# A change to a kernel

A Trainium2 kernel in raw Bass. Each change is traced through the code before it is run; then its result is given, and at the end why.

## The inputs

From the reference program:

~~~python
D_MODEL = 2048
BATCH = 1
SEQ = 256
DEPTH = 1
DEC_BATCH = 8
DEC_SEQ = 4
PAST_LEN = 2048
PAGE_SIZE = 128
GDN_HEADS = 8
GDN_DK = 128
GDN_DV = 128
GDN_CONV = 4
MLSTM_HEADS = 8
MLSTM_DK = 128
MLSTM_DV = 128
D_FF = 5632
FFN_CONV = 3
CHUNK = 64
EPS = 1e-6
GDN_QK = GDN_HEADS * GDN_DK
GDN_V = GDN_HEADS * GDN_DV
GDN_QKV = 2 * GDN_QK + GDN_V
ML_QK = MLSTM_HEADS * MLSTM_DK
ML_V = MLSTM_HEADS * MLSTM_DV
ML_QKV = 2 * ML_QK + ML_V
IN_SIZES = (GDN_QKV, GDN_V, GDN_HEADS, GDN_HEADS, ML_QKV, MLSTM_HEADS, MLSTM_HEADS, ML_V, D_MODEL, D_MODEL)
IN_COLS = sum(IN_SIZES)
kernel_name = 'hybrid_gdn_mlstm_convffn_step'
~~~

The reference program's inputs, by name, type and shape:

~~~text
x_prompt: float32 [1, 256, 2048]
x_sample: float32 [8, 4, 2048]
state_gdn_conv: float32 [1, 8, 3, 3072]
state_gdn_S: float32 [1, 8, 8, 128, 128]
state_ml_C: float32 [1, 8, 8, 128, 128]
state_ml_n: float32 [1, 8, 8, 128]
state_ml_m: float32 [1, 8, 8]
state_ffn_conv: float32 [1, 8, 2, 11264]
norm_mix_w: float32 [1, 2048]
w_in: float32 [1, 2048, 12320]
gdn_conv_w: float32 [1, 4, 3072]
gdn_A_log: float32 [1, 8]
gdn_dt_bias: float32 [1, 8]
gdn_norm_w: float32 [1, 128]
w_branch_a: float32 [1, 1024, 2048]
ml_b_i: float32 [1, 8]
ml_b_f: float32 [1, 8]
w_branch_b: float32 [1, 1024, 2048]
w_out: float32 [1, 2048, 2048]
norm_ffn_w: float32 [1, 2048]
w_up: float32 [1, 2048, 11264]
ffn_conv_w: float32 [1, 3, 11264]
w_down: float32 [1, 5632, 2048]
norm_final_w: float32 [2048]
~~~

## The kernel

This version passes the check below. Parts that the changes do not touch are left out, as marked.

~~~python
import itertools
import concourse.bass as bass
from concourse import mybir
from concourse.alu_op_type import AluOpType as ALU
from contextlib import ExitStack
P = 128
F32 = mybir.dt.float32
F32R = mybir.dt.float32r
ACT = mybir.ActivationFunctionType
EPS = 1e-6
NEG = -1e30
SIG_MIN = -40.0
# ... lines 13 to 21 left out
class Steps:
    def __init__(self, sem, names):
        self.sem, self.names, self.at = sem, names.split(), 0
        assert len(set(self.names)) == len(self.names)
    def done(self, name):
        assert self.names[self.at % len(self.names)] == name, (name, self.names[self.at % len(self.names)])
        self.at += 1
        return self.sem, 1
    def after(self, name, r=0):
        return self.sem, r * len(self.names) + self.names.index(name) + 1
    def before(self, r):
        return self.sem, r * len(self.names)
# ... lines 34 to 43 left out
def build(nc, a, o):
    D = a["w_in"].shape[1]
    KT = D // P
    TP = a["x_prompt"].shape[1]
    NB, L = a["x_sample"].shape[0], a["x_sample"].shape[1]
    TS = NB * L
    T = TP + TS
    CH = 128
    NCH = TP // CH
    H = a["state_gdn_S"].shape[2]
# ... lines 54 to 71 left out
    TB = T * 4
    NG = 512
# ... lines 74 to 88 left out
    g_gate, g_branch, g_out, g_ffn = 16, 24, 32, 36
# ... lines 90 to 95 left out
    with ctx:
# ... lines 97 to 123 left out
        whi = nc.alloc_sbuf_tensor_at("w_hi", [P, 4, 4, P], F32R, offset=b_hi)
        wlo = nc.alloc_sbuf_tensor_at("w_lo", [P, 4, 4, P], F32R, offset=b_lo)
# ... lines 126 to 133 left out
        gates = tiles("gates", b_gq, 2 * KT)
        mix_hi, mix_lo = tiles("mix_hi", b_h, KT, F32R), tiles("mix_lo", b_h + KT * TB, KT, F32R)
        mix_a, mix_b = tiles("mix_a", b_zm + 3 * H * TB, 4), tiles("mix_b", b_zm + (3 * H + 4) * TB, 4)
# ... lines 137 to 149 left out
        yts, rs = e2.put("y_s_tiles", [P, 4, TS]), e2.put("rstd", [P, 3])
# ... lines 151 to 206 left out
        for par, reg in enumerate((sx, sy)):
# ... lines 208 to 211 left out
            ec = reg.put(f"eg_last_{par}", [P, NCH + NB])
# ... lines 213 to 220 left out
        S, rr = sy.put("S", [P, P]), sy.put("resid", [P, P])
# ... lines 222 to 230 left out
        ss = sy.put("S_sample", [P, NB, P])
# ... lines 232 to 249 left out
        cs = [s8.put(f"C_sample{i}", [P, NB, P]) for i in range(2)]
        cts_at = s8.at
        cts = s8.put("Ct_sample", [P, NB, P])
# ... lines 253 to 263 left out
        n_out = s10.put("n_rows_out", [NB * H, 2, P])
# ... lines 265 to 269 left out
        ps = ctx.enter_context(nc.psum_tensor("products", [P, 4, NG], F32))
        pm = ctx.enter_context(nc.psum_tensor("mixer", [P, 4, NG], F32))
        bo, bw, bu = pm[:, 3], ps[:, 2], ps[:, 3]
        S_BANKS = (bu, bw, pm[:, 1], bo)
        def sem(name):
            return ctx.enter_context(nc.semaphore(name))
        landed = [sem(f"unit_landed_{s}") for s in range(4)]
        hi_ready, lo_ready = sem("block_hi_ready"), sem("block_lo_ready")
        blocks, bank_free = sem("blocks_multiplied"), sem("bank_free")
# ... lines 279 to 290 left out
        st_d = Steps(sem("start_dve"), "nw " + " ".join(f"lo{f}" for f in range(KT))
# ... lines 292 to 295 left out
        prep_a = Steps(sem("prep_act"), "c0 c1 c2 lr si1 si2 sz sqh d1 d2 rn1 rn2 kg0 kg1 kg2 psb1s "
                       + " ".join(f"psb{l}" for l in LEVELS) + " psb6")
        prep_d = Steps(sem("prep_dve"), " ".join(f"cv{t}{j}" for j in range(1, GC) for t in range(3))
                       + " sql d0 d1 d2 bd1 bd2 k q ke qe bv0 bv1 bv2 at1 at2 n0a n0b xt0 xt0s x0 x0s pt1 pt2 n1a n1b n2 xx1s xx1 xt1s xt1 "
                       + " ".join(f"n{l + 1} xx{l} xt{l}" for l in LEVELS[1:-1]) + " xx5 xt5a xt5b xx6a xx6b")
# ... lines 301 to 307 stand in the diff
        md_ = Steps(sem("mlstm_dve"), "so D0 D0b D1 Ds pt1 pt2 qw prs prm sum dl0 dl1 C0 np ns ns2 mx rc h ho cs1 cs2 cs3 cs4 lo")
        mp = Steps(sem("mlstm_pool"), "kv4 km cs")
        mt = Steps(sem("mlstm_pe"), "ktr vtr kq ct0 ct1 num ns cq den so cp C")
        gate_a = Steps(sem("gates_act"), "expA abs exp ln beta eG er4 er wi emt fw sw")
        gate_d = Steps(sem("gates_dve"), "smr lin mi sp g G gl1 gl2 colsA colsB colsE nbA nbB lf b c mm1 mm2 bl1 bl2 ml1 ml2 "
# ... lines 313 to 327 left out
        up_d = Steps(sem("up_dve"), "og " + " ".join(f"g{m} gc{m}a gc{m}b" for m in range(4)) + " ov "
                     + " ".join(f"v{m} vc{m}a vc{m}b ac{m}a ac{m}b lo{m}" for m in range(4)))
# ... lines 330 to 335 left out
        fin_p = Steps(sem("final_pool"), " ".join(f"sq{f} add{f}" for f in range(KT - 1)) + " s4")
        y_t = Steps(sem("y_pe"), " ".join(f"t{f}" for f in range(KT - 1)) + " sum sums t15")
        y_a = Steps(sem("y_act"), "w0 ws0 " + " ".join(f"w{f} ws{f} r{f - 1}" + (" rs%d" % (f // 4 - 1) if f % 4 == 0 else "") for f in range(1, KT - 1))
                    + " r14 q qs ln exp lns exps s10 s11")
        y_d = Steps(sem("y_dve"), "w15 ws15 s00a s00b r15 rs3 s01 ss")
        Y_PARTS = [slice(0, NG), slice(NG, D // 2), slice(0, D // 2), slice(D // 2, D)]
        def seqs(ap, step, lo, hi):
            return ap.rearrange("p (b s) -> p b s", s=step)[:, :, lo:hi]
        def seqs3(ap, step, lo, hi):
            return ap.rearrange("p t (b s) -> p t b s", s=step)[:, :, :, lo:hi]
        def spaced(ap, step):
            return bass.AP(tensor=ap.tensor, offset=ap.offset, ap=list(ap.ap)[:-1] + [[step, NB], [1, L]])
        def own(t):
            ap = t[:]
            return bass.AP(tensor=ap.tensor, offset=ap.offset, ap=[ap.ap[0], [TS + L, NB], [1, L]])
        def own_kq(s):
            ap = kqs[:]
            return bass.AP(tensor=ap.tensor, offset=ap.offset + 2 * L * s, ap=[ap.ap[0], [2 * TS, NB // 2], [TS + L, 2], [1, L]])
        def of_chunks(ap):
            return ap.rearrange("p (c t) -> p c t", c=NCH)
        def one(t, i):
            return t[:, bass.ds(i, 1)].rearrange("p a t -> p (a t)")
# ... lines 358 to 384 left out
        def _(sp):
# ... lines 386 to 433 left out
            sp.wait_ge(*md_.before(H))
            sp.wait_ge(cs_out, 32 * H)
            sp.wait_ge(*mt.before(H))
            sp.wait_ge(*ma.before(H))
# ... lines 438 to 491 left out
        def split_hi(q, n, ring, tail=False, then=0, first=False, slots=4):
# ... lines 493 to 497 left out
            nc.scalar.activation(ring_slot(whi, whi2, n, ring), raw[:, s % slots, 4 * j:4 * j + 4], ACT.Copy).then_inc(hi_ready, 1)
        def split_lo(q, n, ring, tail=False, then=0, first=False, slots=4):
# ... lines 500 to 503 left out
            nc.vector.tensor_tensor(ring_slot(wlo, wlo2, n, ring), raw[:, s % slots, 4 * j:4 * j + 4],
                                    ring_slot(whi, whi2, n, ring).bitcast(F32), ALU.subtract).then_inc(lo_ready, 1)
# ... lines 506 to 533 left out
        def _(pool):
# ... lines 535 to 596 left out
            def prepare(h):
                x4, kq, xx, ec, g = *handed[h % 2][:2], *handed[h % 2][-2:], gq[h % 2]
# ... lines 599 to 609 left out
                if h >= 2:
                    pool.wait_ge(*scan_d.before(h - 1))
                    pool.wait_ge(*scan_p.before(h - 1))
                pool.tensor_copy(ec[:, 0:NCH].unsqueeze(2), seqs(grow[:, 1, 0:TP], CH, CH - 1, CH)).then_inc(*prep_p.done("ec1"))
                pool.tensor_copy(ec[:, NCH:].unsqueeze(2), seqs(grow[:, 1, TP:T], L, L - 1, L)).then_inc(*prep_p.done("ec2"))
# ... lines 615 to 620 left out
                if h:
                    pool.wait_ge(*scan_t.after("ksS", h - 1))
# ... lines 623 to 628 left out
                if h >= 2:
                    pool.wait_ge(*scan_t.before(h - 1))
# ... lines 631 to 633 left out
            def scan(h):
                yield 12
                pool.wait_ge(*scan_a.after("vn_s", h))
                if h:
                    pool.wait_ge(*scan_t.before(h))
                else:
                    for steps in (gate_d, gate_a, gate_t):
                        pool.wait_ge(*steps.before(1))
# ... lines 642 to 648 stand in the diff
            def mlstm(i):
                yield -2
                if i:
                    pool.wait_ge(*mt.after("vtr", i - 1))
                else:
                    for steps in (prep_d, prep_a, prep_t, scan_d, scan_a, scan_t):
# ... lines 655 to 663 left out
                pool.wait_ge(*ma.after("kw2", i))
# ... lines 665 to 668 left out
                pool.tensor_tensor(c[:], c[:], mrow[:, 2 * T + TS:].unsqueeze(2).to_broadcast([P, NB, P]),
# ... lines 670 to 675 left out
            pool.wait_ge(*md_.before(H))
# ... lines 677 to 680 left out
            def add_square(steps, tile, r, names, y_done):
# ... lines 682 to 685 left out
                pool.tensor_tensor(ssq[:], ssq[:], sqt[:], ALU.add).then_inc(*steps.done(names[1]))
                pool.wait_ge(*steps.after(names[1], r))
            with pool.Fori(0, 4) as i:
                for m in range(4):
                    add_square(ot_p, bass.ds(4 * i + m, 1), i, (f"s{m}", f"a{m}"), freed(i + g_out, m))
# ... lines 691 to 722 left out
        def _(act):
# ... lines 724 to 726 left out
            for f in range(KT):
# ... lines 728 to 730 left out
                if f % 4 == 3 and f < 15:
                    act.wait_ge(first_in[f // 4], 16)
                    nc.scalar.activation(whi[:, f // 4], raw[:, 0, f - 3:f + 1], ACT.Copy).then_inc(hi_ready, 1)
# ... lines 734 to 792 left out
            def prepare(h):
                x4, kq, qe, ke, pt, kg, bv, xx, ec = handed[h % 2]
# ... lines 795 to 837 left out
                if h >= 2:
                    act.wait_ge(*scan_t.before(h - 1))
# ... lines 840 to 857 left out
            def scan_begins(h):
                yield 0
                act.wait_ge(*scan_t.after("T0", h))
                nc.scalar.activation(vn[0][:], bw[:, 0:P], ACT.Copy).then_inc(*scan_a.done("vn0"))
            def scan(h):
                yield 1
                act.wait_ge(ss_out, 32 * h)
                act.dma_start(ss[:], a["state_gdn_S"][0][:, h].rearrange("b k v -> k b v")).then_inc(ss_in, 16)
                yield 5
                act.wait_ge(*scan_t.after("T1", h))
                nc.scalar.activation(vn[1][:], bw[:, 2 * P:3 * P], ACT.Copy).then_inc(*scan_a.done("vn1"))
                yield 6
                act.wait_ge(*scan_t.after("ksS", h))
                nc.scalar.activation(kqS[:], bu[:, 2 * P:3 * P], ACT.Copy).then_inc(*scan_a.done("ks_s"))
                yield 11
                act.wait_ge(*scan_t.after("TS", h))
                nc.scalar.activation(vn_s[:], bu[:, 3 * P:], ACT.Copy).then_inc(*scan_a.done("vn_s"))
                yield 14
                act.wait_ge(*scan_t.after("oS", h))
                act.wait_ge(*scan_d.before(h))
                nc.scalar.activation(sqo[:], bo[:, 0:T], ACT.Square).then_inc(*scan_a.done("sqo"))
                act.wait_ge(*scan_a.after("sqo", h))
                nc.scalar.activation(sqo_hi[:], sqo[:], ACT.Copy).then_inc(*scan_a.done("sqh"))
# ... lines 881 to 890 stand in the diff
                        act.wait_ge(*steps.before(1))
# ... lines 892 to 899 stand in the diff
                act.dma_start(cs[i % 2][:], a["state_ml_C"][0][:, i].rearrange("b v k -> v b k")).then_inc(cs_in, 16)
            def rows_load(i):
                act.dma_start(mrow[:], to_all(m_scr, i, MR)).then_inc(mrow_in, 16)
            def mlstm_first():
                yield 0
                for steps in (prep_d, prep_a, prep_p, prep_t, scan_d, scan_a, scan_p, scan_t):
# ... lines 906 to 911 left out
            def mlstm(i):
                yield 0
                act.wait_ge(*md_.after("Ds", i))
                nc.scalar.activation(md[:, 0:TP + P], md[:, 0:TP + P], ACT.Exp).then_inc(*ma.done("d1"))
                nc.scalar.activation(md[0:TS, TP + P:], md[0:TS, TP + P:], ACT.Exp).then_inc(*ma.done("d2"))
# ... lines 917 to 919 left out
                for c in range(3):
                    nc.scalar.activation(kw[:, c], pm[:, 0, c * P:(c + 1) * P], ACT.Copy, scale=cols[:, 4, c, i:i + 1]).then_inc(*ma.done(f"kw{c}"))
                act.wait_ge(*mt.after("vtr", i))
                nc.scalar.activation(vt[:, :, 0:P], pm[:, 1, 0:3 * P].rearrange("p (c n) -> p c n", c=3), ACT.Copy).then_inc(*ma.done("v0"))
                yield 2
                for half, bank in enumerate((pm[:, 3], bw)):
                    act.wait_ge(*mt.after(f"ct{half}", i))
                    nc.scalar.activation(cts[:, 4 * half:4 * half + 4].rearrange("p b k -> p (b k)"), bank,
                                         ACT.Copy).then_inc(*ma.done(f"ct{half}"))
                yield 3
                act.wait_ge(*md_.after("sum", i))
                nc.scalar.activation(den_hi[:, 0:P], mpt[:, 0:P], ACT.Copy).then_inc(*ma.done("dh0"))
                nc.scalar.activation(den_hi[:, P:T], den_in, ACT.Copy).then_inc(*ma.done("dh1"))
                act.wait_ge(*md_.after("so", i))
                nc.scalar.activation(so[:], so[:], ACT.Exp, scale=-1.0).then_inc(*ma.done("so1"))
                act.wait_ge(*ma.after("so1", i))
                nc.scalar.activation(so[:], so[:], ACT.Ln, bias=1.0).then_inc(*ma.done("so2"))
                act.wait_ge(*ma.after("so2", i))
                nc.scalar.activation(so[:], so[:], ACT.Exp, scale=-1.0).then_inc(*ma.done("so3"))
                yield 5
                act.wait_ge(*mt.after("cq", i))
                nc.scalar.activation(cq4[:], pm[:, 2, 0:P], ACT.Copy).then_inc(*ma.done("cq"))
# ... lines 942 to 946 left out
                act.wait_ge(*md_.before(i))
                nc.scalar.activation(dn[:], pm[:, 1, 0:T], ACT.Abs).then_inc(*ma.done("abs"))
                yield 7
                act.wait_ge(*mt.after("cp", i))
                nc.scalar.activation(cout[:], bu[:, 2 * P:3 * P], ACT.Copy).then_inc(*ma.done("cp"))
                yield 9
                if i + 1 < H:
                    act.wait_ge(*md_.after("mx", i))
                    act.wait_ge(*mp.after("cs", i))
                    rows_load(i + 1)
                act.wait_ge(*md_.after("ho", i))
                nc.scalar.activation(one(mh_hi, i), mh[:], ACT.Copy).then_inc(*ma.done("hi"))
                yield 11
                act.wait_ge(*ma.after("cp", i))
                act.dma_start(o["p_C"][0, 0][i], cout[:]).then_inc(cs_out, 16)
                act.wait_ge(*md_.after("cs4", i))
# ... lines 963 to 969 left out
            act.wait_ge(*md_.before(H))
# ... lines 971 to 974 left out
            with act.Fori(0, 4) as i:
                def sig(name, tile):
                    nc.scalar.activation(one(gates, tile), one(gates, tile), ACT.Sigmoid).then_inc(*br_a.done(name))
# ... lines 978 to 982 left out
                def upper(h):
                    for m in (2 * h, 2 * h + 1):
                        act.wait_ge(*br_d.after(f"s{m}", i))
                        nc.scalar.activation(one(mix_hi, 4 * i + m), mix_b[:, m], ACT.Copy).then_inc(*br_a.done(f"hi{m}"))
# ... lines 987 to 989 left out
            with act.Fori(0, 4) as i:
                def residual():
                    act.wait_ge(*ot_t.after("xs", i))
                    nc.scalar.activation(x2[:, bass.ds(4 * i, 4), TP:T], in_four(pm[:, 3, T:T + P]), ACT.Copy).then_inc(*ox_a.done("xs"))
                    for k in range(4):
                        act.wait_ge(*ot_t.after(f"x{k}", i))
                        nc.scalar.activation(one(x2, 4 * i + k)[:, 0:TP], pm[:, k, 0:TP], ACT.Copy).then_inc(*ox_a.done(f"x{k}"))
                def evacuate(m, done):
                    act.wait_ge(*freed(i + g_out, m))
# ... lines 999 to 1002 left out
            nc.scalar.activation(n_out[0:NB * H, 0], pm[0:NB * H, 2, 0:P], ACT.Copy).then_inc(*no_a.done("s"))
            nc.scalar.activation(n_out[0:H, 1], pm[0:H, 3, 0:P], ACT.Copy).then_inc(*no_a.done("p"))
            act.wait_ge(*no_a.after("p"))
            act.dma_start(o["s_n"][0].rearrange("b h k -> (b h) k"), n_out[0:NB * H, 0]).then_inc(stored, 16)
# ... lines 1007 to 1014 left out
            for c, n in enumerate(CHUNKS):
                def up(i, last):
# ... lines 1017 to 1028 left out
                    def upper(m, done):
                        act.wait_ge(*up_d.after(f"ac{m}b", r))
                        nc.scalar.activation(one(u_hi, 4 * i + m), ac[:, m % 2], ACT.Copy).then_inc(*up_a.done(f"hi{m}"))
# ... lines 1032 to 1058 left out
                else:
# ... lines 1060 to 1068 left out
                    def rows(t):
# ... lines 1070 to 1072 left out
                        if t % 4 == 3:
                            nc.scalar.activation(ys_rows[:, t // 4], pm[:, 2 + t % 2, TP:TP + P], ACT.Copy).then_inc(*y_a.done(f"rs{t // 4}"))
# ... lines 1075 to 1090 left out
            for half in range(2):
# ... lines 1092 to 1095 left out
                nc.scalar.activation(y_rows[:, 1, cc], y_rows[:, 1, cc], ACT.Copy, scale=rs[:, 1:2]).then_inc(*y_a.done(f"s1{half}"))
            act.wait_ge(*y_d.after("ss"))
# ... lines 1098 to 1101 left out
        def _(dve):
            tt, tc, ts, stt = nc.vector.tensor_tensor, nc.vector.tensor_copy, nc.vector.tensor_scalar, nc.vector.scalar_tensor_tensor
# ... lines 1104 to 1106 left out
            for m in range(4):
                nc.vector.tensor_copy(n_p[:, m:m + 1], eps[:]).then_inc(bank_free, 1)
            dve.wait_ge(*st_t.after("norm"))
            tc(wn[:, 0], bw[:, 0:KT]).then_inc(*st_d.done("nw"))
            for f in range(KT):
                dve.wait_ge(*st_a.after(f"hi{f}"))
                stt(h_lo[:, f], pm[:, f % 4, 0:T], wn[:, 0, f:f + 1], h_hi[:, f].bitcast(F32),
                    ALU.mult, ALU.subtract).then_inc(*st_d.done(f"lo{f}"))
                if f % 4 == 3 and f < 15:
                    dve.wait_ge(hi_ready, f // 4 + 1)
                    tt(wlo[:, f // 4], raw[:, 0, f - 3:f + 1], whi[:, f // 4].bitcast(F32), ALU.subtract).then_inc(lo_ready, 1)
# ... lines 1118 to 1124 left out
            def gates_rows():
                for b in range(4):
# ... lines 1127 to 1131 left out
                    stt(squares[1][:], x_c, 1.0, x_c, ALU.mult, ALU.mult, accum_out=ss_part[:, 1, b:b + 1]).then_inc(*st_d.done(f"sq{b}"))
# ... lines 1133 to 1136 left out
                tc(n_s[:].rearrange("p b h -> p (b h)"), pm[:, 0, 256:256 + NB * H]).then_inc(*st_d.done("ns"))
# ... lines 1138 to 1142 left out
                tt(ss_pair[:], ss_part[:, :, 0:2], ss_part[:, :, 2:4], ALU.add).then_inc(*st_d.done("s1"))
                step(st_d, "s1")
                tt(ss_sum[:], ss_pair[:, :, 0], ss_pair[:, :, 1], ALU.add).then_inc(*st_d.done("s2"))
# ... lines 1146 to 1209 left out
            def evacuate(t):
# ... lines 1211 to 1213 left out
                if kind == "g" and m < 3:
# ... lines 1215 to 1222 left out
                    tt(seqs(to[:, GPAD + TP:], GS, GPAD, GS), src[:, TP:T].rearrange("p (b s) -> p b s", s=L),
                       r_tok[:, TP:T].rearrange("p (b s) -> p b s", s=L), ALU.mult).then_inc(bank_free, 1)
# ... lines 1225 to 1244 left out
                tt(to, src, r_tok[:], ALU.mult).then_inc(bank_free, 1)
# ... lines 1246 to 1252 left out
            def prepare(h):
                x4, kq, qe, ke, pt, kg, bv, xx, ec = handed[h % 2]
                q_, k_, v_ = (qkv[:, t] for t in range(3))
                def d(name, instruction, then=False):
                    instruction.then_inc(*prep_d.done(name))
                    if then:
                        step(prep_d, name, h)
# ... lines 1260 to 1309 left out
                dve.wait_ge(*prep_t.after("kk", h))
                step(prep_d, "bd2", h)
                kk = (pm[:, 2, 0:TP], pm[0:TS, 2, T:T + TS])
                for (n, cc), name, kk_ in zip(halves, ("at1", "at2"), kk):
# ... lines 1314 to 1354 left out
            def scan(h):
                x4, kq, qe, ke, pt, kg, bv, xx, ec = handed[h % 2]
                def d(name, instruction):
                    instruction.then_inc(*scan_d.done(name))
                yield 1
                dve.wait_ge(*scan_t.after("u0", h))
                dve.wait_ge(ss_out, 32 * h)
                d("S0", tc(S[:], bu[:, 0:P]))
                yield 3
                dve.wait_ge(*scan_t.after("k1", h))
                d("R1", stt(rr[:], bw[:, P:2 * P], nbeta[:, 1, h:h + 1], bv[:, 1], ALU.mult, ALU.add))
                yield 8
                dve.wait_ge(*scan_t.after("u1", h))
                d("S1", stt(S[:], S[:], ec[:, 1:2], bu[:, P:2 * P], ALU.mult, ALU.add))
                yield 9
                dve.wait_ge(*scan_t.after("trS", h))
                d("rs", stt(r_s[0:TS], bw[0:TS, 3 * P:], nbeta[0:TS, 2, h:h + 1], bv[0:TS, 2], ALU.mult, ALU.add))
# ... lines 1372 to 1390 stand in the diff
                    dve.wait_ge(*steps.before(H))
                dve.wait_ge(ss_out, 32 * H)
                dve.wait_ge(lrow_out, 32 * H)
                nc.vector.memset(vt[:, :, P:], 1.0).then_inc(vt_ones, 1)
                nc.vector.memset(qws[:], 0.0).then_inc(qws_zero, 1)
                nc.vector.memset(mps[:], 0.0).then_inc(qws_zero, 1)
            def mlstm(i):
                def d(name, instruction):
                    instruction.then_inc(*md_.done(name))
                q_t, o_t = one(zm, i), one(zm, 3 * H + i)
                yield 0
                dve.wait_ge(*in_place("m", i))
                dve.wait_ge(*ma.before(i))
# ... lines 1404 to 1406 left out
                d("D0", stt(md[:, 0:P], mrow[:, 0:P], cols[:, 3, 0, i:i + 1], incl[:], ALU.add, ALU.min))
                d("D0b", ts(md[:, P:TP], mrow[:, P:TP], cols[:, 3, 0, i:i + 1], 0.0, ALU.add, ALU.min))
                d("D1", stt(md[:, TP:TP + P], mrow[:, P:TP], cols[:, 3, 1, i:i + 1], incl[:], ALU.add, ALU.min))
                d("Ds", stt(md[0:TS, TP + P:], mrow[0:TS, TP:T], cols[0:TS, 3, 2, i:i + 1], incl_s[:], ALU.add, ALU.min))
                yield 1
                dve.wait_ge(*mt.after("kq", i))
                dve.wait_ge(*ma.after("d2", i))
                d("pt1", stt(mpt[:, 0:TP + P], pm[:, 2, 0:TP + P], QSCALE, md[:, 0:TP + P], ALU.mult, ALU.mult))
                dve.wait_ge(qws_zero, 2)
                d("pt2", stt(mps[0:TS], pm[0:TS, 2, TP + P:MS], QSCALE, md[0:TS, TP + P:], ALU.mult, ALU.mult))
# ... lines 1417 to 1419 left out
                step(md_, "qw", i)
                d("prs", tt(in_seq(prd), own(qws), n_s[:, :, i:i + 1].to_broadcast([P, NB, L]), ALU.mult))
                step(md_, "pt2", i)
                step(md_, "prs", i)
                d("prm", tt(prd[0:TS], prd[0:TS], mps[0:TS], ALU.add))
                d("sum", tt(mh[:, P:TP], mpt[:, P:TP], mpt[:, TP:TP + P], ALU.add))
                yield 4
                dve.wait_ge(*ma.after("dh1", i))
                step(md_, "sum", i)
# ... lines 1429 to 1432 left out
                step(md_, "C0", i)
# ... lines 1434 to 1436 left out
                step(md_, "ns", i)
                d("ns2", tt(n_h, n_h, bu[:, 136:136 + NB], ALU.add))
                yield 7
                dve.wait_ge(*ma.after("abs", i))
                d("mx", tt(dn[:], dn[:], mrow[:, T:2 * T], ALU.max))
                step(md_, "mx", i)
                d("rc", nc.vector.reciprocal(dn[:], dn[:]))
                yield 8
                step(md_, "rc", i)
                d("h", tt(mh[:], pm[:, 0, 0:T], dn[:], ALU.mult))
                step(md_, "h", i)
                dve.wait_ge(*ma.after("so3", i))
# ... lines 1449 to 1452 left out
                for k, bank in enumerate((pm[:, 3], bw, pm[:, 2], pm[:, 1])):
                    pair = cs[i % 2][:, 2 * k:2 * k + 2].rearrange("p b v -> p (b v)")
                    d(f"cs{k + 1}", tt(pair, pair, bank[:, 0:2 * P], ALU.add))
                yield 10
                dve.wait_ge(*ma.after("hi", i))
                d("lo", tt(one(mh_lo, i), mh[:], one(mh_hi, i).bitcast(F32), ALU.subtract))
            front(dve, weights,
                  [Lane(0, gates_rows())] + [Lane(PREP_AT[h], prepare(h)) for h in range(H)]
                  + [Lane(SCAN_AT[h], scan(h)) for h in range(H)] + [Lane(MLSTM_AT[0] - 6, mlstm_first())]
                  + [Lane(MLSTM_AT[i], mlstm(i)) for i in range(H)])
            evacuate(SLOTS // 4 - 1)
            with dve.Fori(0, 4) as i:
                def first(h, c):
# ... lines 1466 to 1477 stand in the diff
                    for m in (2 * h, 2 * h + 1):
                        dve.wait_ge(*br_a.after(f"hi{m}", i))
                        tt(one(mix_lo, 4 * i + m), mix_b[:, m], one(mix_hi, 4 * i + m).bitcast(F32), ALU.subtract)\
                            .then_inc(*br_d.done(f"lo{m}"))
                points = []
                for h in range(2):
                    points += [(8 * h + 3 + k % 2 + 4 * (k // 2), lambda h=h, k=k: (first, second)[k // 2](h, k % 2)) for k in range(4)]
# ... lines 1485 to 1488 left out
            with dve.Fori(0, 4) as i:
                def evacuate(m, done):
                    dve.wait_ge(blocks, 16 * (i + q_out) + done)
                    dve.wait_ge(*ox_a.after(f"x{m}", i))
                    t = one(x2, 4 * i + m)
                    tt(t, t, ps[:, m, 0:T], ALU.add).then_inc(bank_free, 1)
                def rest(m, done):
                    dve.wait_ge(*ot_a.after(f"hi{m}", i))
                    stt(one(f_lo, 4 * i + m), one(x2, 4 * i + m), wn[:, 1, bass.ds(4 * i + m, 1)],
                        one(f_hi, 4 * i + m).bitcast(F32), ALU.mult, ALU.subtract).then_inc(*ot_d.done(f"lo{m}"))
# ... lines 1499 to 1508 left out
            for c, n in enumerate(CHUNKS):
                def up(i, last):
# ... lines 1511 to 1520 left out
                    def turned(m, n_, q_, done):
                        dve.wait_ge(blocks, 16 * (2 * i + q_) + done)
                        tt(seqs(uu[:, m, FPAD + TP:], FS, FPAD, FS), ps[:, m, TP:T].rearrange("p (b s) -> p b s", s=L),
                           r2[:, TP:T].rearrange("p (b s) -> p b s", s=L), ALU.mult).then_inc(*up_d.done(f"{n_}{m}"))
                        tt(uu[:, m, FPAD:FPAD + TP], ps[:, m, 0:TP], r2[:, 0:TP], ALU.mult).then_inc(bank_free, 1)
                    def taps(dst, m, n_, offset):
                        tile = bass.ds(4 * r + (m + offset), 1)
                        for j, k in ((1, "a"), (2, "b")):
# ... lines 1529 to 1532 left out
                            stt(dst[:, m], uu[:, m, j:j + FV], fcw[:, j, tile], dst[:, m], ALU.mult, ALU.add)\
# ... lines 1534 to 1553 left out
                    def rest(m, done):
                        dve.wait_ge(*up_a.after(f"hi{m}", r))
                        tt(one(u_lo, 4 * i + m), ac[:, m % 2], one(u_hi, 4 * i + m).bitcast(F32), ALU.subtract).then_inc(*up_d.done(f"lo{m}"))
# ... lines 1557 to 1561 left out
                def down(q_, tile, at=0, n=4, first=False):
                    def evacuate(m, done):
                        dve.wait_ge(blocks, 16 * q_ + (at + done))
                        t = one(x2, tile + m)
                        tt(t, t, ps[:, m, 0:T], ALU.add).then_inc(bank_free, 1)
# ... lines 1567 to 1580 left out
            def scale(name, cc):
                ts(y_rows[:, 0, cc], y_rows[:, 0, cc], rs[:, 0:1], None, ALU.mult).then_inc(*y_d.done(name))
# ... lines 1583 to 1593 left out
            ts(ys_rows[:], ys_rows[:], rs[:, 2:3], None, ALU.mult).then_inc(*y_d.done("ss"))
        @block.tensor
        def _(pe):
# ... lines 1597 to 1604 left out
            def turn_x(f):
                if f % 4 == 0:
                    pe.wait_ge(x_in[f // 4], 48)
                if f >= 4:
                    pe.wait_ge(*st_d.after(f"lo{f - 4}"))
# ... lines 1610 to 1612 left out
            def product(out, w_hi, w_lo, x_hi, x_lo, start, stop):
                mm(out, w_hi, x_hi, start=start, stop=False)
                mm(out, w_hi, x_lo, start=False, stop=False)
                return mm(out, w_lo, x_hi, start=False, stop=stop)
            def gates_rows():
# ... lines 1618 to 1625 left out
                turn(pm[:, 0, 256:256 + NB * H], n_rows[:], NB * H).then_inc(*st_t.done("consts"))
# ... lines 1627 to 1659 left out
            def prepare(h):
                x4, kq, qe, ke, pt, kg, bv, xx, ec = handed[h % 2]
# ... lines 1662 to 1667 left out
                pe.wait_ge(*prep_d.after("sql", h))
# ... lines 1669 to 1685 left out
                mm(pm[:, 2, TP:TP + 2 * TS], k4[:], qkv[:, 0:2, TP:T], start=True, stop=True).then_inc(*prep_t.done("kk"))
# ... lines 1687 to 1717 left out
                for c in range(NCH):
                    last = mm(pm[:, 2, 64 * c:64 * c + 64], at_[:, P * c:P * c + P], xx[:, 0, P * c:P * c + 64], start=True, stop=True)
                last.then_inc(*prep_t.done("p6"))
                yield 26
# ... lines 1722 to 1728 stand in the diff
                x4, kq, qe, ke, pt, kg, bv, xx, ec = handed[h % 2]
                c0, c1 = slice(0, P), slice(P, TP)
                yield 0
                pe.wait_ge(*prep_d.after("xx6b", h))
                pe.wait_ge(*scan_d.before(h))
                pe.wait_ge(*scan_a.before(h))
                mm(bw[:, 0:P], xx[:, 1, c0], bv[:, 0], start=True, stop=True).then_inc(*scan_t.done("T0"))
# ... lines 1736 to 1740 left out
                mm(bu[:, 0:P], kg[:, 0], vn[0][:], start=True, stop=True).then_inc(*scan_t.done("u0"))
                yield 3
                pe.wait_ge(*scan_d.after("S0", h))
                mm(bw[:, P:2 * P], ke[:, c1], S[:], start=True, stop=True).then_inc(*scan_t.done("k1"))
                yield 5
                pe.wait_ge(*scan_d.after("R1", h))
                mm(bw[:, 2 * P:3 * P], xx[:, 1, c1], rr[:], start=True, stop=True).then_inc(*scan_t.done("T1"))
# ... lines 1748 to 1750 left out
                for h2 in range(2):
                    for g in range(NB // 2):
                        last = mm(bu[g * TS:(g + 1) * TS, 2 * P:3 * P], kqs[:, 2 * g + h2], ss[:, 2 * g + h2], start=h2 == 0, stop=h2 == 1)
                last.then_inc(*scan_t.done("ksS"))
# ... lines 1755 to 1758 left out
                mm(bu[:, P:2 * P], kg[:, 1], vn[1][:], start=True, stop=True).then_inc(*scan_t.done("u1"))
                yield 9
                mm(bw[:, 3 * P:], tok_k[:], kqS[:], start=True, stop=True).then_inc(*scan_t.done("trS"))
                yield 11
                pe.wait_ge(*scan_d.after("rs", h))
                pe.wait_ge(*prep_p.after("x4", h))
                mm(bu[:, 3 * P:], x4[:], r_s[:], start=True, stop=True).then_inc(*scan_t.done("TS"))
# ... lines 1766 to 1768 left out
                mm(bo[:, TP:T], kqS[:], tok_q[:], start=False, stop=True).then_inc(*scan_t.done("oS"))
                yield 16
                pe.wait_ge(*scan_d.after("sql", h))
                mm(bw[:, 0:T], ones[:].bitcast(F32R), sqo_hi[:], start=True, stop=False)
                mm(bw[:, 0:T], ones[:].bitcast(F32R), sqo_lo[:], start=False, stop=True).then_inc(*scan_t.done("nrm"))
# ... lines 1774 to 1778 left out
                pe.wait_ge(*scan_d.after("go", h))
                for k, bank in enumerate(S_BANKS):
                    r = slice(k * TS, (k + 1) * TS)
                    last = mm(bank[:, 0:2 * P], kg[r, 2], vnm[r].rearrange("p b v -> p (b v)"), start=True, stop=True)
                last.then_inc(*scan_t.done("Ss"))
            def mlstm(i):
                q_t, k_t, v_t = (one(zm, s * H + i) for s in range(3))
                yield 0
                if i == 0:
                    for steps in (prep_d, prep_a, scan_d, scan_a, scan_p):
# ... lines 1789 to 1791 left out
                pe.wait_ge(*md_.before(i))
                pe.wait_ge(*ma.before(i))
# ... lines 1794 to 1808 left out
                pe.wait_ge(*ma.after("v0", i))
                pe.wait_ge(*md_.after("pt2", i))
                mm(pm[:, 0, 0:TP], vt[:, 0, 0:P], mpt[:, 0:TP], start=True, stop=False)
                mm(pm[:, 0, P:TP], vt[:, 1, 0:P], mpt[:, TP:TP + P], start=False, stop=True).then_inc(*mt.done("num"))
                for c in range(NCH):
                    mm(bu[:, 0:P + 1], kw[:, c], vt[:, c], start=c == 0, stop=c == NCH - 1)
                mm(bu[:, 136:136 + NB], kw[:, 2], seq[:], start=True, stop=True).then_inc(*mt.done("ns"))
                yield 4
                pe.wait_ge(*md_.after("prm", i))
                pe.wait_ge(*ma.after("ct1", i))
                for b in range(NB):
# ... lines 1820 to 1825 left out
                pe.wait_ge(*md_.after("dl1", i))
# ... lines 1827 to 1829 left out
                pe.wait_ge(*ma.after("cq", i))
                mm(pm[:, 0, TP:T], cq4[:], tok4[:], start=True, stop=True).then_inc(*mt.done("so"))
                yield 7
                pe.wait_ge(*md_.after("ns2", i))
                turn(bu[:, 2 * P:3 * P], ctn[:, 0:P], P).then_inc(*mt.done("cp"))
                yield 8
                pe.wait_ge(*mp.after("km", i))
                pe.wait_ge(*ma.after("abs", i))
# ... lines 1838 to 1841 left out
            def weights(slot):
                t, j = slot // 4, slot % 4
                if j == 0:
                    pe.wait_ge(bank_free, t + 3 if t >= 4 else 4)
                pe.wait_ge(lo_ready, slot + 1)
                if t == 0:
                    pe.wait_ge(*st_d.after(f"lo{4 * j + 3}"))
                for k in range(4):
                    kk = 4 * j + k
                    last = product(front_bank(t), whi[:, j, k], wlo[:, j, k], h_hi[:, kk], h_lo[:, kk], kk == 0, kk == KT - 1)
# ... lines 1852 to 1855 left out
            def column_tile(q, b0, n, bank, free, x_hi, x_lo, ring, mixer=None, stages=0, b_all=0, n_all=16, x_last=None):
                pe.wait_ge(bank_free, free)
                for j in range(n):
# ... lines 1859 to 1861 left out
                    hi, lo = ring_slot(whi, whi2, b0 + j, ring), ring_slot(wlo, wlo2, b0 + j, ring)
                    for k in range(4):
                        kk = 4 * j + k
                        last = product(ps[:, bank, 0:T], hi[:, k], lo[:, k], x_hi[:, kk], x_lo[:, kk],
                                       kk == 0, kk == 4 * n - 1)
                    last.then_inc(blocks, 1)
                    b = b_all + j
                    for _ in range((b + 1) * stages // n_all - b * stages // n_all):
                        next(mixer, None)
            def pe_group(q, g, x_hi, x_lo, mixer=None, stages=0, ring=4, b0=0, n=4, x_last=None, banks=4):
                for m in range(4):
# ... lines 1873 to 1879 stand in the diff
                    pe.wait_ge(bank_free, 8 * i + (4 * g_branch + 2 * u + 2))
                    if u == 1:
                        pe.wait_ge(*md_.before(H))
                    for j in range(4):
# ... lines 1884 to 1890 stand in the diff
            pe.wait_ge(*ma.before(H))
            def turn_input(i):
                pe.wait_ge(x_in2, 32 * i + 32)
                pe.wait_ge(*ox_a.before(i))
                turn(pm[:, 3, T:T + P], xg4[:], P).then_inc(*ot_t.done("xs"))
                for m in range(4):
                    for n, t0, c in PARTS[:2]:
                        last = turn(pm[:, m, t0:t0 + n], xg[:, c, m * P:(m + 1) * P], n)
# ... lines 1899 to 1904 stand in the diff
            for j in range(FC):
                last = turn(pm[:, 1, j * 2 * FT:(j + 1) * 2 * FT], fw_rows[:, j], 2 * FT)
            last.then_inc(*n2_t.done("w"))
            turn(pm[0:NB * H, 2, 0:P], n_s[:].rearrange("p b h -> p (b h)"), P)
            turn(pm[0:H, 3, 0:P], n_p[:], P).then_inc(*no_t.done("tr"))
# ... lines 1910 to 1917 left out
            def down_first(q, g, n, visits, x_last):
                for b, (m, j) in enumerate(late(n)):
                    if j == 0:
                        pe.wait_ge(bank_free, 4 * g + (m + 1))
# ... lines 1922 to 1924 left out
                    hi, lo = ring_slot(whi, whi2, b, 8), ring_slot(wlo, wlo2, b, 8)
                    for k in range(4):
                        kk = 4 * j + k
                        last = product(ps[:, m, 0:T], hi[:, k], lo[:, k], u_hi[:, kk], u_lo[:, kk], kk == 0, kk == 4 * n - 1)
# ... lines 1929 to 1933 left out
            for c, n in enumerate(CHUNKS):
# ... lines 1935 to 1971 left out
                else:
                    def turn_y(t):
# ... lines 1974 to 1979 left out
                        if t >= 5 and t % 4 in (1, 2):
                            pe.wait_ge(*y_a.after(f"rs{t // 4 - 1}"))
# ... lines 1982 to 2022 left out
def kernel(**inputs):
# ... lines 2024 to 2031 left out
    one = lambda n: (1, x[0]) + arrays[n].shape[2:]
# ... lines 2033 to 2038 left out
~~~

## The check

Each version is built for the chip and then run in the instruction-level simulator with its race detector on. The run must end, and the outputs must be finite and agree with the reference within bounds. A version can fail by a data race, a semaphore race, a deadlock, NaN or inf, wrong values, a read of memory that it has not written, or a refusal by the build. The simulator fills memory that was never written with NaN and refuses most reads of bytes that still belong to an earlier tile. The race detector takes semaphore waits and drains, with what follows from them, as order. Queue order serves between TensorE's matmuls and transposes, except in the row-tile case below; on another engine it does not order a compute instruction's write after an earlier compute instruction's read, whatever the distance. It also counts as data races, when nothing orders them, two engines on one PSUM bank and 32-partition quadrant, reads included; two matmuls from different row tiles of one tiling mode into one bank and quadrant; and two Pool instructions in which different Q7 cores both read or both write the same 16 partitions, the cores being counted from each operand's start partition. A wait on an engine's compute instruction covers its earlier compute instructions. Most reads of SBUF or PSUM bytes last written under another tensor's name are refused, padding included.

## Change 1, to the kernel above

~~~diff
--- before.py
+++ after.py
@@ -301,7 +301,7 @@
         prep_p = Steps(sem("prep_pool"), "la lb sq ec1 ec2 k4 kq0 kq1 x4")
         prep_t = Steps(sem("prep_pe"), "last norm tr kk kq trs " + " ".join(f"p{l} xx{l}" for l in LEVELS) + " p6 xx6")
         scan_a = Steps(sem("scan_act"), "vn0 vn1 ks_s vn_s sqo sqh rs1 rs2 hi")
-        scan_d = Steps(sem("scan_dve"), "S0 R1 S1 rs sql go ss1 ss2 lo")
+        scan_d = Steps(sem("scan_dve"), "S0 R1 S1 rs sql go ss1 ss2 lo ss3")
         scan_p = Steps(sem("scan_pool"), "vnm goz")
         scan_t = Steps(sem("scan_pe"), "T0 u0 k1 T1 ksS u1 trS TS oS nrm Ss")
         ma = Steps(sem("mlstm_act"), "d1 d2 kw0 kw1 kw2 v0 ct0 ct1 dh0 dh1 so1 so2 so3 cq abs cp hi")
@@ -642,7 +642,7 @@
                     pool.wait_ge(stored, 32)
                 pool.tensor_tensor(vnm[:], vn_s[:].unsqueeze(1).to_broadcast([P, 2, P]),
                                    seq2[:].unsqueeze(2).to_broadcast([P, 2, P]), ALU.mult).then_inc(*scan_p.done("vnm"))
-                yield 19
+                yield 18
                 pool.wait_ge(*scan_d.after("go", h))
                 apart(pool)
                 pool.tensor_tensor(gout[:], gout[:], zt[h % 3][:], ALU.mult).then_inc(*scan_p.done("goz"))
@@ -881,10 +881,9 @@
                 yield 16
                 act.wait_ge(*scan_t.after("nrm", h))
                 nc.scalar.activation(rso[:], bw[:, 0:T], ACT.Ln, bias=eps[:], scale=1.0 / P).then_inc(*scan_a.done("rs1"))
-                yield 17
                 act.wait_ge(*scan_a.after("rs1", h))
                 nc.scalar.activation(rso[:], rso[:], ACT.Exp, scale=-0.5).then_inc(*scan_a.done("rs2"))
-                yield 20
+                yield 19
                 act.wait_ge(*scan_p.after("goz", h))
                 if h == 0:
                     for steps in (gate_d, gate_a, gate_t):
@@ -892,8 +891,8 @@
                     act.wait_ge(grow_out, 16)
                     act.wait_ge(mrow_out, 16)
                 nc.scalar.activation(one(go_hi, h), gout[:], ACT.Copy).then_inc(*scan_a.done("hi"))
-                yield 22
-                act.wait_ge(*scan_d.after("ss2", h))
+                yield 24
+                act.wait_ge(*scan_d.after("ss3", h))
                 act.dma_start(o["p_S"][0, 0][h], S[:]).then_inc(ss_out, 16)
                 act.dma_start(o["s_S"][0][:, h].rearrange("b k v -> k b v"), ss[:]).then_inc(ss_out, 16)
             def c_load(i):
@@ -1372,19 +1371,24 @@
                 yield 15
                 dve.wait_ge(*scan_a.after("sqh", h))
                 d("sql", tt(sqo_lo[:], sqo[:], sqo_hi[:].bitcast(F32), ALU.subtract))
-                yield 18
+                yield 17
                 dve.wait_ge(*scan_a.after("rs2", h))
                 dve.wait_ge(*scan_a.before(h))
                 d("go", stt(gout[:], bo[:, 0:T], wgn[:], rso[:], ALU.mult, ALU.mult))
-                for k in range(2):
-                    yield 20 + k
-                    dve.wait_ge(*scan_t.after("Ss", h))
-                    for b in range(4 * k, 4 * k + 4):
-                        last = stt(ss[:, b], ss[:, b], ec[:, NCH + b:NCH + b + 1], S_BANKS[b // 2][:, b % 2 * P:(b % 2 + 1) * P], ALU.mult, ALU.add)
-                    d(f"ss{k + 1}", last)
+                def samples(name, first, last):
+                    for b in range(first, last):
+                        done = stt(ss[:, b], ss[:, b], ec[:, NCH + b:NCH + b + 1], S_BANKS[b // 2][:, b % 2 * P:(b % 2 + 1) * P], ALU.mult, ALU.add)
+                    d(name, done)
+                yield 20
+                dve.wait_ge(*scan_t.after("Ss", h))
+                samples("ss1", 0, 2)
                 yield 21
+                samples("ss2", 2, 5)
+                yield 22
                 dve.wait_ge(*scan_a.after("hi", h))
                 d("lo", tt(one(go_lo, h), gout[:], one(go_hi, h).bitcast(F32), ALU.subtract))
+                yield 23
+                samples("ss3", 5, NB)
             def mlstm_first():
                 yield 0
                 for steps in (prep_a, prep_p, prep_t, scan_a, scan_p, scan_t):
@@ -1466,12 +1470,12 @@
                     m = 2 * h + c
                     dve.wait_ge(blocks, 16 * (i + q_branch) + (8 * h + 4))
                     dve.wait_ge(*br_a.after(f"sa{m}", i))
-                    tt(mix_a[:, m], one(gates, 4 * i + m), ps[:, c, 0:T], ALU.mult).then_inc(bank_free, 1)
+                    tt(mix_a[:, m], one(gates, 4 * i + m), ps[:, 2 + c, 0:T], ALU.mult).then_inc(bank_free, 1)
                 def second(h, c):
                     m = 2 * h + c
                     dve.wait_ge(blocks, 16 * (i + q_branch) + (8 * h + 8))
                     dve.wait_ge(*br_a.after(f"sb{m}", i))
-                    tt(mix_b[:, m], one(gates, 4 * i + m + KT), ps[:, 2 + c, 0:T], ALU.mult).then_inc(bank_free, 1)
+                    tt(mix_b[:, m], one(gates, 4 * i + m + KT), ps[:, c, 0:T], ALU.mult).then_inc(bank_free, 1)
                     dve.wait_ge(*freed(2 * i + (g_branch + h), 2 + c))
                     tt(mix_b[:, m], mix_b[:, m], mix_a[:, m], ALU.add).then_inc(*br_d.done(f"s{m}"))
                 def rest(h):
@@ -1722,7 +1726,7 @@
                 pe.wait_ge(*prep_a.after("psb6", h))
                 pe.wait_ge(*prep_d.after("xt5b", h))
                 if h:
-                    pe.wait_ge(*scan_d.after("ss2", h - 1))
+                    pe.wait_ge(*scan_d.after("ss3", h - 1))
                 mm(pm[:, 1, 0:P], psb[:, 0:P], of_chunks(xx[:, 1, 0:TP])[:, :, 64:], start=True, stop=True)\
                     .then_inc(*prep_t.done("xx6"))
             def scan(h):
@@ -1873,7 +1877,8 @@
                     column_tile(q, b0 + n * m, n, m % banks, 4 * g + (m + 5 - banks), x_hi, x_lo, ring, mixer, stages, n * m, 4 * n, x_last)
                 for _ in mixer or ():
                     pass
-            pe.wait_ge(bank_free, 4 * g_branch + 4)
+            pe.wait_ge(*md_.after("cs4", H - 1))
+            pe.wait_ge(*ma.after("cp", H - 1))
             with pe.Fori(0, 4) as i:
                 for u in range(4):
                     x_hi, x_lo = ((go_hi, go_lo), (mh_hi, mh_lo))[u % 2]
@@ -1884,7 +1889,7 @@
                         pe.wait_ge(lo_ready, 16 * (i + q_branch) + (4 * u + j + 1))
                         for k in range(4):
                             kk = 2 * j + k // 2
-                            last = product(ps[:, 2 * (u % 2) + k % 2, 0:T], whi[:, j, k], wlo[:, j, k], x_hi[:, kk], x_lo[:, kk],
+                            last = product(ps[:, 2 * ((u + 1) % 2) + k % 2, 0:T], whi[:, j, k], wlo[:, j, k], x_hi[:, kk], x_lo[:, kk],
                                            kk == 0, kk == 7)
                         last.then_inc(blocks, 1)
             pe.wait_ge(*br_d.before(3))
@@ -1899,6 +1904,7 @@
                     last.then_inc(*ot_t.done(f"x{m}"))
             with pe.Fori(0, 4) as i:
                 turn_input(i)
+                pe.wait_ge(bank_free, 4 * g_out + 4)
                 pe_group(i + q_out, i + g_out, mix_hi, mix_lo, ring=8, x_last=br_d.before(4))
             pe.wait_ge(fw_in, 16)
             pe.wait_ge(*ox_a.before(4))
~~~

### Trace

1. Hunks in order.
 - `scan_d` gains a tenth name, `ss3`.
 - Pool `goz` moves from stage 19 to 18.
 - ACT `rs2` joins stage 16, `hi` moves from 20 to 19, and the state stores move from 22 to 24 and wait on `ss3`.
 - DVE `go` moves from 18 to 17. The update of `ss` is split 2/3/3 at stages 20, 21 and 23, with `lo` at 22.
 - The branch evacuations swap bank pairs: `first` reads `ps[:, 2 + c]`, `second` reads `ps[:, c]`.
 - PE `xx6` waits on `ss3`.
 - The PE wait on `bank_free` 100 before the branch becomes `cs4` and `cp` of the last head.
 - The branch products go to bank `2 * ((u + 1) % 2) + k % 2`.
 - The output loop gains a wait on `bank_free` 132.

2. Name order. `Steps.done` asserts the list order. The DVE generator issues `go`, `ss1`, `ss2`, `lo`, `ss3`, and the list reads `go ss1 ss2 lo ss3`, so it matches. `after` and `before` use `len(self.names)`, so every round now counts 10 everywhere. ACT issues `sqo sqh rs1 rs2 hi`, in its list's order.

3. `samples` by hand. `ss1` takes b = 0,1 (bank `bu`). `ss2` takes b = 2,3 (`bw`) and 4 (`pm[:, 1]`). `ss3` takes 5 (`pm[:, 1]`) and 6,7 (`bo`). All eight are covered once. Is a wait missing before `ss2` and `ss3`? The DVE has already passed `scan_t.after("Ss", h)`, whose increment sits on the last of the four matmuls, and each call touches different slices of `ss`. The operands are as before, with one PSUM tensor each.

4. Is anything read after `ss2` but before `ss3` overwritten?
 - `pm[:, 1]`: `xx6` of the next head writes it and now waits on `ss3`.
 - `bw`: T0 of the next head waits on `scan_d.before(h)`, which now includes `ss3`. The later writes to `bu` and `bo` follow T0 on the PE.
 - `ec`: Pool writes it for head h after `scan_d.before(h - 1)`, that is, all of round h-2, which is the earlier user of that parity.
 - `ss` and `S`: the stores wait on `ss3`, which also covers `S1`. The next load and `S0` wait on `ss_out` 32h.
 Other writers of these banks inside the left-out part of `prepare` cannot be read here.

5. Does the earlier chain close? `rs2` waits on `rs1`, its own engine's producer. `go` (17) waits on `rs2` (16), `goz` (18) on `go`, and `hi` (19) on `goz`. The PE `Ss` waits on `go`, so `bo` and `bw` have been read by then: `go` reads `bo`, and `rs1` read `bw` before `rs2`. `lo` at 22 waits on `hi`. Every wait points to an earlier or equal stage.

6. Can the longer scan cross the next head and deadlock? The ACT stores are at 24; the next head's load, on the same queue, is one stage after its start and waits on those stores. So a head spacing of about 23 or more is needed. `SCAN_AT`, `PREP_AT`, `MLSTM_AT` and `front` are left out. `prepare` runs to stage 26 on the PE with the single banks `pm[:, 1]` and `pm[:, 2]`, which suggests a wider spacing. The same goes for `mlstm_first`, which waits on `ss_out` 32H on the DVE. This is a residual risk and not a finding.

7. Branch banks. For u = 0 the products go to ps banks 2,3; for u = 1 to 0,1; then 2,3 and 0,1 again. `first` of half h waits on blocks 8h+4 (through u = 2h) and reads 2+c. `second` waits on 8h+8 (u = 2h+1) and reads c. Writers and readers agree.

8. `bank_free` by numbers. Four initial increments and 96 front tiles make 100.
 - i=0, u=0 waits for 98, which leaves the last two front tiles uncovered. Their banks must then differ from 2,3. `bw` and `bu` are ps 2 and 3 and belong to the mixer, and `weights` waits `t + 3`, a two-bank alternation, so the front tail sits in ps 0,1 (`front_bank` itself is left out).
 - i=0, u=1 waits for 100: all front tiles are out before banks 0,1 are written.
 - u=2 waits for 102: `first` of half 0 has freed 2,3. u=3 waits for 104: `second` has freed 0,1.
 - i=1, u=0 waits for 106: `first` of half 1 has freed 2,3.
 - i=3, u=3 waits for 128, which is 24 past 104: half 0 of i=3 has freed 0,1.
 The DVE order is first, first, second, second (points 3, 4, 7, 8), as the counts require.

9. Removed wait before the branch: what did it also cover? For u=0 the written banks are `bw` and `bu`.
 - DVE's last reads of them: `ns2` (`bu`) and the `bw` term of `cs1` to `cs4`. All are at or before `cs4`, now awaited.
 - ACT's last reads: `ct1` (`bw`) and `cp` (`bu`). `cp` is awaited and `ct1` is earlier on ACT.
 A DVE read of tile 95 meanwhile uses another bank, and the Trainium skill's PSUM page says collisions are per bank and quadrant.

10. Are the operands of u=0 complete? `go_hi` and `go_lo` come from `hi` and `lo` of the scan. `scan_d` and `scan_a` are in the PE's list of steps at `mlstm(0)`; the wait itself is in left-out lines. Independently, the DVE's `mlstm(i)` follows `scan` in its lanes, so `cs4` covers `lo`, which waited on `hi`. For u=1, `md_.before(H)` covers `mh_lo`, and that waited on `hi` of ACT. The weight blocks keep their `lo_ready` waits. No DVE instruction before `cs4` waits on the branch, so the new wait makes no cycle; tile 95's evacuation needs only products issued earlier.

11. Output group. `column_tile` waits 4g + m + 1, so m=0 of i=0 waits for 129. After the swap, 129 and 130 free banks 2,3, and 131 and 132 free 0,1. Alone, m=0 would write bank 0 too early. The added `pe.wait_ge(bank_free, 4 * g_out + 4)` is 132 and stands before `pe_group`, so all four banks are free. On later trips it is met at once, and the normal order 0,1,2,3 gives 133 and on. The 132nd increment depends on no product of the output group, so there is no cycle. `turn_input` writes only `pm`, after the `md_` and `ma` waits.

12. Weighing. No printed line leaves an access unordered. The riskiest new access is the u=0 product into ps 2,3 before tile 95 is evacuated; `cs4` and `cp` close it, and the 100 at u=1 closes the other pair. The swap's consequence in the output group is closed by 132. What remains is the left-out stage table (a deadlock if heads are spaced too closely) and any left-out wait on `ss1` or `ss2`. The forecast is a pass.

Verdict before the run: it passes the check (chance of passing: 80 in 100).

### Result

The version passed the check. It also gave the right result on a Trainium2 chip.

## Why change 1 passed

A near version failed with a data race:

~~~text
PsumBankConflict: PSUM bank conflict (core 0): DVE READ(products) and the earlier PE WRITE(products) both use PSUM bank 0, partitions 0-31, and nothing orders them: the earlier instruction is PE instruction #6386 and engine DVE is only synchronized with PE instructions through #6365.
Prior Instruction I-18495 :  PE Matmult out=[dt.float32@products_set:[[2048, 128], [1, 288]]] in=[dt.float32r@mix_hi_62_set+864:[[4608, 128], [1, 288]], dt.float32r@w_lo_51_set+384:[[2048, 128], [1, 128]]] start_tensor_calc=False stop_tensor_calc=False tile_size=(128, 128) tile_position=(0, 0)  update:S[blocks_multiplied]++1
[cut]
~~~

From that version to this one:

~~~diff
--- before.py
+++ after.py
@@ -1905,4 +1905,5 @@
             with pe.Fori(0, 4) as i:
                 turn_input(i)
+                pe.wait_ge(bank_free, 4 * g_out + 4)
                 pe_group(i + q_out, i + g_out, mix_hi, mix_lo, ring=8, x_last=br_d.before(4))
             pe.wait_ge(fw_in, 16)
~~~

The risk lies at the hand-over from the branch to the output group. The branch evacuations now free `ps` banks 2 and 3 first: `first` reads `ps[:, 2 + c]` and `second` reads `ps[:, c]`. After 128 increments of `bank_free`, the 129th and 130th free banks 2 and 3, the 131st bank 0 and the 132nd bank 1.

The output group's first column tile writes bank 0 and waits only for 4·32 + 1 = 129. That proves that bank 2 is free, not that `second` has read bank 0. The added `pe.wait_ge(bank_free, 4 * g_out + 4)` waits for 132, so all four banks are read out before the first product.

The near version lacks only that line. Its message names this place: a PE write to bank 0 of `products` that takes `mix_hi` against a DVE read of the same bank, with DVE synchronized with PE only through #6365. The read is most likely that of `second` in the last trip, for the message does not print the DVE instruction.

The deciding rule comes from the code (a count must name the bank freed) and from the PSUM page, which forbids two engines at once on one bank and quadrant.

The trace in hindsight. The forecast was right. Step 11 decided it: 129 and 130 free banks 2 and 3, 131 and 132 free 0 and 1, and the added wait is 132. Steps 7 and 8 recount correctly too (98, 100, 102, 104, 106, 128). Step 6 rested on the left-out stage table, steps 8 and 9 on the left-out `front_bank`, and step 4 on left-out writers in `prepare`. The pass settles those doubts for the checker: no deadlock from head spacing and no conflict with the last front tiles. The chip run gave the right result as well.

To carry over. When a change swaps the order in which PSUM banks are freed under one counting semaphore, recount the first wait of the next group that uses those banks, and check which bank each increment stands for.
